# A change to a kernel

A Trainium2 kernel in Tile. Each change is traced through the code before it is run; then its result is given, and at the end why.

## The inputs

From the reference program:

~~~python
D_MODEL = 1024
BATCH = 1
SEQ = 256
DEPTH = 2
CHUNK = 64
Q_BLOCK = 128
P_DIM = 256
MLA_HEADS = 8
MLA_NOPE = 64
MLA_ROPE = 32
MLA_V = 64
Q_LORA = 256
KV_LORA = 256
ROPE_BASE = 10000.0
SB_HEADS = 8
SB_DIM = 64
FOX_HEADS = 16
FOX_DIM = 64
D_FF = ((-(-8 * D_MODEL // 3)) + 255) // 256 * 256
DEEPNORM_ALPHA = (2.0 * DEPTH) ** 0.25
DEEPNORM_BETA = (8.0 * DEPTH) ** -0.25
N_EVEN = (DEPTH + 1) // 2
N_ODD = DEPTH // 2
IN_A = Q_LORA + KV_LORA + MLA_ROPE
IN_B = 3 * SB_HEADS * SB_DIM
IN_C = 3 * FOX_HEADS * FOX_DIM + FOX_HEADS
MIX_A = MLA_HEADS * MLA_V + SB_HEADS * SB_DIM
MIX_C = FOX_HEADS * FOX_DIM
DEPTH_2 = 1
D_MIX = D_MODEL
RET_HEADS = 4
RET_DK = 128
RET_DV = 128
RET_CHUNK = 128
NSA_HEADS = 8
NSA_KV_GROUPS = 2
NSA_HPG = NSA_HEADS // NSA_KV_GROUPS
NSA_DH = 64
CMP_LEN = 32
CMP_STRIDE = 16
CMP_HID = 256
SEL_BLOCK = 64
SEL_TOPN = 16
WINDOW = 512
FORCED_SCORE = 1e9
ROPE_THETA = 10000.0
PEER_HEADS = 8
PEER_NKEYS = 128
PEER_TOPK = 16
PEER_DQ = 256
def setup_inputs(seed=0):
    out = dict(first_inputs(seed))
    for name, value in second_inputs(seed + 1).items():
        if name != "x":
            out[name + "_2"] = value
    return out
def setup_inputs(seed=0):
    import zlib
    import numpy as np
    out = dict(_drawn_inputs(seed))
    spreads = {}
    factors = {'a_q_norm': 8.0,
     'a_kv_norm': 8.0,
     'ple_b_gate': 8.0,
     'b_ada_2': 3.448,
     'g_norm_mix_2': 8.0,
     'pe_cmp_k_2': 8.0,
     'pe_cmp_v_2': 8.0,
     'w_cmp_k1_2': 3.569,
     'b_cmp_k1_2': 8.0,
     'w_cmp_k2_2': 3.546,
     'b_cmp_v1_2': 40.966,
     'g_norm_ffn_2': 7.647,
     'g_norm_final_2': 7.789}
    for name, (base, spread) in spreads.items():
        noise = np.random.default_rng([zlib.crc32(name.encode()), seed]).standard_normal(out[name].shape)
        drawn = base * np.exp(spread * noise) if base else spread * noise
        out[name] = __import__('jax').numpy.asarray(drawn.astype(out[name].dtype))
    for name, factor in factors.items():
        out[name] = (out[name] * factor).astype(out[name].dtype)
    return out
~~~

## The kernel

This version passes the check below. Parts that the changes do not touch are left out, as marked.

~~~python
import math
from contextlib import ExitStack
import numpy as np
import concourse.bass as bass
import concourse.tile as tile
from concourse import mybir
from concourse.ap import dram_disjoint_views
F32 = mybir.dt.float32
F32R = mybir.dt.float32r
BF = mybir.dt.bfloat16
U32 = mybir.dt.uint32
I32 = mybir.dt.int32
AF = mybir.ActivationFunctionType
ALU = mybir.AluOpType
AX = mybir.AxisListType
PSUM = bass.MemoryType.PSUM
DRAM = bass.MemoryType.DRAM
NEG = -1e30
# ... lines 19 to 25 stand in the diff
DFF = 2816
NF = DFF // 128
W2C = [4, 4, 4, 4, 4, 2]
A_GROUPS = [352, 352, 352]
C_GROUPS = [400, 384, 256]
M_GROUPS = [384, 408, 512, 512, 512, 512, 512]
VEC = {}
_n = 0
for _k, _w in (("ln1g0", 8), ("ln1b0", 8), ("ln2g0", 8), ("ln2b0", 8), ("ln1g1", 8), ("ln1b1", 8),
               ("ln2g1", 8), ("ln2b1", 8), ("qn", 2), ("kvn", 2), ("gmix", 8), ("gffn", 8),
               ("bada", 48), ("c", 8), ("pek", 16), ("pev", 16)):
    VEC[_k] = (_n, _w)
    _n += _w
NVEC = _n
ROWS = ["ln1g0", "ln1b0", "ln2g0", "ln2b0", "pleb0", "ln1g1", "ln1b1", "ln2g1", "ln2b1", "pleb1",
        "bga1", "bga2", "gfin", "misc"]
CON = {}
CON_W = {}
for _c, _items in (("conP", (("ident", 128), ("ones", 128), ("iota", 128))),
                   ("con0", (("chunk", 128), ("pastT", 128), ("past01", 128), ("negtri", 128), ("mlatab", 256),
                             ("mlac", 64), ("mlas", 64))),
                   ("con1", (("causal", 128), ("cumu", 256), ("foxab", 4))),
                   ("conM", (("causal2", 128), ("retc", 256), ("rets", 256), ("nsac", 128), ("nsas", 128),
                             ("dmat", 1024), ("cmask", 32), ("csel", 8), ("cblk", 512), ("fold", 32)))):
    _n = 0
    for _k, _w in _items:
        CON[_k] = (_c, _n, _w)
        _n += _w
    CON_W[_c] = _n
def constants():
    f = np.float32
    out = {c: np.zeros((128, n), f) for c, n in CON_W.items()}
    def put(k, a):
        c, o, w = CON[k]
        a = np.asarray(a, f)
        out[c][:a.shape[0], o:o + w] = a.reshape(a.shape[0], w)
    i = np.arange(128)
    put("ident", np.eye(128))
    put("ones", np.ones((128, 128)))
    for k in ("causal", "causal2"):
        put(k, np.where(i[None, :] <= i[:, None], 0.0, NEG))
    put("chunk", np.where(i[None, :] // 64 <= i[:, None] // 64, 0.0, NEG))
    past = i[:, None] < i[None, :]
    put("pastT", np.where(past, 0.0, NEG))
    put("past01", past)
    put("negtri", -(i[:, None] >= i[None, :]).astype(f))
    put("cumu", np.arange(128)[:, None] <= np.arange(256)[None, :])
    def rope(dim):
        inv = (1.0 / (f(10000.0) ** (np.arange(0, dim, 2, dtype=f) / f(dim)))).astype(f)
        ang = (np.arange(256, dtype=f)[:, None] * inv[None, :]).astype(f)
        return np.cos(ang), np.sin(ang)
    def tok(a):
        return a.reshape(2, 128, -1).transpose(1, 0, 2)
    c, s = rope(32)
    put("mlac", tok(np.concatenate([c, c], 1)))
    put("mlas", tok(np.concatenate([-s, s], 1)))
    put("mlatab", np.concatenate([np.ones((64, 256)), c.T, c.T, -s.T, s.T], 0))
    c, s = rope(128)
    put("retc", tok(np.concatenate([c, c], 1)))
    put("rets", tok(np.concatenate([-s, s], 1)))
    c, s = rope(64)
    put("nsac", tok(np.concatenate([c, c], 1)))
    put("nsas", tok(np.concatenate([-s, s], 1)))
    dm = np.zeros((128, 4, 256))
    d = np.arange(256)[None, :] - np.arange(128)[:, None]
    for h in range(4):
        lg = np.log1p(-(2.0 ** (-5.0 - h)))
        dm[:, h] = np.where(d >= 0, np.exp(np.where(d >= 0, d, 0) * lg), 0.0) * 128.0 ** -0.5
    put("dmat", dm)
    put("iota", np.broadcast_to(i, (128, 128)))
    ab = np.zeros((32, 4))
    ab[0::2] = [0.0, 1.0, -8.0, 0.0]
    ab[1::2] = [8.0, 0.0, 0.0, 1.0]
    put("foxab", ab)
    t = np.arange(256).reshape(2, 128).T
    n = np.arange(16)
    cm = np.where((16 * n + 31 <= t[:, :, None]) & (n < 15), 0.0, NEG)
    put("cmask", cm)
    put("fold", i[:, None] % 32 == np.arange(32)[None, :])
    put("csel", i[:, None] // 16 == np.arange(8)[None, :])
# ... lines 106 to 124 left out
def prep(z):
# ... lines 126 to 157 left out
    for l in range(2):
# ... lines 159 to 162 left out
        for h in range(2):
            k = 0
            for i, n in enumerate(W2C):
# ... lines 166 to 178 left out
    for i, a in enumerate([np.concatenate([kc, ks, kw], 1), np.concatenate([vc, vs, vw, gt.reshape(D, 24)], 1), nq, rq, rk, rv, rg]):
# ... lines 180 to 191 left out
    o["up"] = np.ascontiguousarray(z["peer_up_2"][0])
# ... lines 193 to 199 left out
        for nm in ("ln1", "ln2"):
# ... lines 201 to 213 left out
        for nm in ("ln1", "ln2"):
# ... lines 215 to 227 left out
def build(tc, nc, I, out, dbg=None):
    P = 128
    es = ExitStack()
    cp = es.enter_context(tc.tile_pool(name="cp", bufs=1))
    wp = es.enter_context(tc.tile_pool(name="wp", bufs=1))
    xp = es.enter_context(tc.tile_pool(name="xp", bufs=2))
# ... lines 234 to 237 left out
    def nm(s):
        cnt[0] += 1
        return f"{s}_{cnt[0]}"
    def acc():
        return ps.tile([P, 512], F32, tag="acc", name=nm("acc"))
    def mt():
        return ps.tile([P, 512], F32, tag="mt", name=nm("mt"))
# ... lines 245 to 259 left out
    ga = cp.tile([P, 2, D], F32, name="ga")
# ... lines 261 to 265 left out
    def load(src, n, part, lo_eng=None, before=None, behind=None):
# ... lines 267 to 274 left out
        for o in range(0, n, part):
            hi = wp.tile([P, 1024], F32R, tag="wh", name=nm("wh"), bufs=4)
            lo = wp.tile([P, 1024], F32R, tag="wl", name=nm("wl"), bufs=4)
            eng = dve if lo_eng is None else lo_eng[(o // part) % len(lo_eng)]
            i = act.copy(hi[:, :part], r[:, o:o + part])
            j = eng.tensor_sub(lo[:, :part], r[:, o:o + part], hi[:, :part].bitcast(F32))
# ... lines 281 to 290 left out
    class Ordered:
        def __init__(self, eng, on):
            self.eng, self.on, self.last = eng, on, None
        def __getattr__(self, name):
            f = getattr(self.eng, name)
            def issue(*args, **kw):
                inst = f(*args, **kw)
                if self.on:
                    after(inst, self.last)
                self.last = inst
# ... lines 301 to 312 left out
    def mm3(o, lh, ll, rh, rl, first, last):
        mm(o, lh, rh, start=first, stop=False)
        mm(o, lh, rl, start=False, stop=False)
        mm(o, ll, rh, start=False, stop=last)
# ... lines 317 to 320 left out
        if dbg is not None and key in dbg:
# ... lines 322 to 330 left out
    def csl(half):
        return slice(half * 512, (half + 1) * 512)
# ... lines 333 to 337 left out
    def token_major(T, srcs, widths_kc, n, cb, K=8, hook=None, tail=0, before=None, lo_eng=None, behind=None,
                    between=None):
        banks = [acc(), acc()]
        last = []
        k = 0
        for src, kc in zip(srcs, widths_kc):
            for h, l in load(src, kc * n, 2 * n, lo_eng, None if k else before, behind):
                for kk in range(2):
# ... lines 346 to 348 left out
                    if k >= K - tail:
                        last.append((k, h[:, s], l[:, s]))
# ... lines 351 to 354 left out
        for tt in range(2):
            if tt and between:
                between()
            for k, h, l in last:
# ... lines 359 to 375 left out
        after(act.activation(r, var, AF.Sqrt, bias=eps, scale=scale), prev)
        dve.reciprocal(r, r)
        return r
    def transposed(src, g=None, b=None, between=None):
        T = T_tiles(range(4))
        ms = [mt().rearrange("p (k t) -> p k t", k=2) for _ in range(4)]
        for tt in range(2):
# ... lines 383 to 387 left out
        if g is None:
            for j in range(4):
                T["last"] = put_hl(*T[j], ms[j])
            return T
        for j0 in (0, 2):
# ... lines 393 to 404 left out
            for j, t in zip((j0, j0 + 1), ts):
                if j:
                    T["last"] = put_hl(*T[j], t)
        return T
    def halves_T(src, g=None, b=None):
        T = T_tiles(range(4))
        ms = []
        def half(tt):
            if not ms:
                ms.extend(mt().rearrange("p (k t) -> p k t", k=2) for _ in range(4))
# ... lines 415 to 417 left out
            for j in range(4):
# ... lines 419 to 430 left out
                T["last", tt] = T["last"] = put_hl(h, l, t)
# ... lines 432 to 435 left out
    def layer_norm(r, grow, brow, between=None):
        parts = (slice(0, 384), slice(384, 768))
        rest = slice(768, D)
        for tt in range(2):
            st = sp.tile([P, 2, 6], F32, tag="st", name=nm("st"), bufs=2)
            mv = sp.tile([P, 3], F32, tag="mv", name=nm("mv"))
            for hh in range(2):
                dve.bn_stats(st[:, hh], r[:, tt, csl(hh)])
# ... lines 444 to 458 left out
        for half in range(2):
# ... lines 460 to 463 left out
    def new_x():
        return xp.tile([P, 2, D], F32, tag="x", name=nm("x"))
    def residual(x, r):
        def cb(tt, half, b):
            dve.scalar_tensor_tensor(r[:, tt, csl(half)], x[:, tt, csl(half)], ROOT2, b, op0=ALU.mult, op1=ALU.add)
        return cb
    def logits(q, k, mask, rows=128):
        banks = [mt(), mt()]
# ... lines 472 to 487 left out
    def transposeP(pt):
        outs = []
        for j in range(2):
            m = mt()
# ... lines 492 to 527 left out
    def act_set(i, prev=None):
        prev = prev or act.last
# ... lines 530 to 559 left out
    def ada_sum(g, a):
        br = row("bga1" if g == 2 else "bga2") if g in (2, 5) else None
        for hh in range(2):
            m = acc()
            if br is not None:
                mm(m, C("ones"), a[:, csl(hh)], start=True, stop=True)
                ada["adds"].append((ga[:, g // 3, csl(hh)], m, br[:, csl(hh)]))
# ... lines 567 to 573 left out
    def square_sum(x, tt, half):
        sq = sp.tile([P, 512], BF, tag="sqd", name=nm("sqd"), bufs=1)
        act.activation(sq, x[:, tt, csl(half)], AF.Square, accum_out=sqs[:, tt, half:half + 1])
    def rms_rows(x, xn, tt):
# ... lines 578 to 580 left out
        rooted = act.last
        i = dve.tensor_scalar(xn[:, tt, csl(0)], x[:, tt, csl(0)], rs, None, op0=ALU.mult)
        act.activation(xn[:, tt, csl(1)], x[:, tt, csl(1)], AF.Copy, scale=rs)
# ... lines 584 to 592 left out
    def ple_proj(half):
        (h, lo), (wh, wl) = ple["x"], ple["w"]
        for tt in range(2):
            b = acc()
            for k in range(2):
                mm3(b, h[:, k, tsl(tt)], lo[:, k, tsl(tt)], wh[:, csl(k)], wl[:, csl(k)], k == 0, k == 1)
            after(act.copy(ple["out"][:, tt, csl(half)], b), normed[0])
    def ffn_ple(x, l, ada_ids, gb):
        with tc.tile_pool(name=f"ff{l}", bufs=1) as fp:
# ... lines 602 to 605 left out
            ada["gate"] = T["last"]
# ... lines 607 to 619 left out
            r = new_x()
# ... lines 621 to 636 left out
            r2 = new_x()
            mark = ple["mark"] = {}
            def cbp(tt, half, b):
                t = fp.tile([P, 512], F32, tag="plet", name=nm("plet"), bufs=2)
                mark["b", tt] = dve.tensor_add(t, b, br[:, csl(half)])
# ... lines 642 to 644 left out
                dve.tensor_mul(t, t, pr[:, tt, csl(half)])
                mark["x", tt] = dve.tensor_add(r2[:, tt, csl(half)], t, r[:, tt, csl(half)])
# ... lines 647 to 652 left out
            halves(T, f"pg_{l}", cbp, between=lambda: half_T(1),
                   behind=[(None, normed[2])] * 2 + [(None, T["last", 0])] * 2)
# ... lines 655 to 662 left out
    x = new_x()
    identb = cp.tile([P, P], BF, name="identb")
    sc = cp.tile([P, 8], F32, name="sc")
    def load_x_T(j):
        s = csl(j)
# ... lines 668 to 676 left out
    with tc.tile_pool(name="a0", bufs=1) as hp:
# ... lines 678 to 689 left out
        with tc.tile_pool(name="a0p", bufs=1) as pp0:
# ... lines 691 to 717 left out
            def small_T(xn, g, tag):
                m = mt().rearrange("p (k t) -> p k t", k=2)
# ... lines 720 to 742 left out
            mkr = mt()
# ... lines 744 to 767 left out
        with tc.tile_pool(name="a0a", bufs=2) as ap:
# ... lines 769 to 783 left out
            def sb_z(m, j, a, last):
                q, k = QK[j][a * 64:(a + 1) * 64, 0], QK[j][a * 64:(a + 1) * 64, 1]
                mm(m[:, 0:256], k[:, 0:128], q, start=True, stop=last)
                mm(m[:, 256:384], k[:, 128:256], q[:, 128:256], start=last, stop=last)
            def sb_soft(j):
                SBS[j] = []
                ms = [mt(), mt()]
# ... lines 791 to 803 left out
            def sb_att(j):
                ATT[j] = []
                for a in range(2):
                    s = SBS[j][a]
                    m2 = mt()
# ... lines 809 to 835 left out
            r = new_x()
# ... lines 837 to 844 left out
    with tc.tile_pool(name="a1", bufs=1) as hp:
# ... lines 846 to 868 left out
        def rest_T():
            ada_sum(*ada["late"].pop(0))
            half_T(1)
            ada_adds(T["last"])
# ... lines 873 to 875 left out
        m = mt()[:32]
# ... lines 877 to 913 left out
        r = new_x()
# ... lines 915 to 926 left out
    def make(eng, first=None):
# ... lines 928 to 935 left out
        after(eng.tensor_sub(lo, r, hi.bitcast(F32)), first)
# ... lines 937 to 940 left out
    with tc.tile_pool(name="a2", bufs=1) as hp:
# ... lines 942 to 949 left out
        def rope_tm(b, nh, d, cc, s_):
            A = hp.tile([P, 512], F32, tag="ropeA", name=nm("rA"), bufs=2)[:, :nh * d].rearrange("p (h d) -> p h d", h=nh)
# ... lines 952 to 954 left out
            dve.tensor_mul(A, bv, cc[:, None, :].to_broadcast([P, nh, d]))
            dve.tensor_mul(Bt[:, :, :hd], bv[:, :, hd:], s_[:, None, :hd].to_broadcast([P, nh, hd]))
            dve.tensor_mul(Bt[:, :, hd:], bv[:, :, :hd], s_[:, None, hd:].to_broadcast([P, nh, hd]))
            return A, Bt
# ... lines 959 to 966 left out
        def cbm0(tt, b):
            A, Bt = rope_tm(b, 6, 64, ctab("nsac", tt), ctab("nsas", tt))
            for d in range(2):
                pool_.tensor_add(kvc[:, 0, tt, :, d], A[:, 0:2], Bt[:, 0:2])
            pool_.tensor_add(ksw[:, tt].rearrange("p a (g d) -> p (a g) d", g=2), A[:, 2:6], Bt[:, 2:6])
# ... lines 972 to 976 left out
        def cbm2(tt, b):
            A, Bt = rope_tm(b, 8, 64, ctab("nsac", tt), ctab("nsas", tt))
            pool_.tensor_add(nqr[:, tt].rearrange("p (h d) -> p h d", h=8), A, Bt)
        def cbm3(tt, b):
            act.activation(sg[:, tt], b, AF.Silu)
        def cbrope(dst):
            def f(tt, b):
                A, Bt = rope_tm(b, 4, 128, ctab("retc", tt), ctab("rets", tt))
                pool_.tensor_add(dst[:, tt].rearrange("p (h d) -> p h d", h=4), A, Bt)
# ... lines 986 to 988 left out
        def tr4(dst, srcs):
            m = mt()
            for i, s in enumerate(srcs):
# ... lines 992 to 1000 left out
        def blocks(n):
            c2 = hp.tile([P, 2, 256], F32, tag="c2", name=nm("c2"))
            m = mt().rearrange("p (g t) -> p g t", g=2)
# ... lines 1004 to 1023 left out
        def hidden_sum(n):
            four = hp.tile([P, 256], F32, tag="hid4", name=nm("hid4"))
            act.copy(four, HID[n])
            b = mt()[:32, :256]
# ... lines 1028 to 1033 left out
        def compressed_T(n):
            hid = HID[n]
            hidT = hp.tile([P, 2, 128], F32, tag="hidT", name=nm("hidT"))
            m = mt()
# ... lines 1038 to 1043 left out
        def compressed(n):
# ... lines 1045 to 1047 left out
            m = mt()
# ... lines 1049 to 1063 left out
        def cmp_logits(tt):
            m = mt()[:, :128]
# ... lines 1066 to 1083 left out
        def cmp_T():
            m = mt()
# ... lines 1086 to 1104 left out
        py = []
# ... lines 1106 to 1111 left out
        def ret_scores(h_):
            m = mt()
# ... lines 1114 to 1141 left out
        def ret_out(y):
            oT.update(T_tiles((2, 3)))
            for j2 in range(2):
                m = mt()
# ... lines 1146 to 1173 left out
            return f
        def first():
            compressed(1)
            PT = transposeP(PS.pop(0))
            cmp_logits(0)
            cmp_logits(1)
            nsa_logits(1)
            nsa_pv(0, PT)
        group8(T, "m_g3", 512, cbrope(rqk[0]), hook={1: lambda: (compressed(0), compressed_T(1)), 2: first, 6: step(1, cmp_T)})
        group8(T, "m_g4", 512, cbrope(rqk[1]), hook={2: step(2), 4: lambda: ret_T(0), 6: step(3)})
        group8(T, "m_g5", 512, cbv, hook={2: step(4), 4: lambda: ret_T(1), 6: step(5)})
        def scores(*hs):
            return lambda: [ret_scores(h) for h in hs]
        group8(T, "m_g6", 512, cbm3, hook={2: scores(0, 1), 4: step(6), 6: scores(2, 3)})
        py += [acc(), acc()]
        for h_ in range(4):
            ret_pv(h_)
        y = ret_norm()
        step(7)()
        xm = new_x()
        act_set(3)
        def cbo(tt, half, b):
            t = hp.tile([P, 512], F32, tag="ropeA", name=nm("mo"), bufs=2)
            mark["b", tt] = dve.tensor_mul(t, b, ga[:, 0, csl(half)])
            mark["x", tt] = dve.tensor_add(xm[:, tt, csl(half)], t, x[:, tt, csl(half)])
            square_sum(xm, tt, half)
            if half:
                mark["n", tt], _ = rms_rows(xm, x, tt)
        halves(oT, "m_out", cbo, hook={4: lambda: ret_out(y)})
    dump("x4", xm)
    for first in (mark["x", 0], mark["n", 0]):
        make(dve, first)
    T = transposed(x, am[:, 1], modT[:, 2], between=lambda: ada_sum(5, last_ada[0]))
    ada_adds(T["last"])
    x = xm
    pp = es.enter_context(tc.tile_pool(name="pp", bufs=1))
    NE, NA = 64, 24
    cnt_b = []
    store = {}
    nxt = [0]
    spare = []
    def block(n=512):
        return pp.tile([P, 516], F32, tag="A", name=nm("A"), bufs=NA)[:, :n]
    def quarters(A):
        return A.rearrange("p (q w) -> p q w", q=4)[:, :, 0:128]
    def keep(e, home=None):
        if NA0 <= e < NB0:
            store[e] = home if home is not None else block(516)
            return quarters(store[e])
        store[e] = home[:, 0:512] if home is not None else spare.pop(0) if spare else block()
        return store[e].rearrange("p (q w) -> p q w", q=4)
    def feed(eng, lag):
        while order and freed and freed[0] <= now[0] - lag:
            freed.pop(0)
            make(eng)
    def down_steps():
        A, b = keep(TURN[nxt[0]]), acc()
        nxt[0] += 1
        for a in range(2):
            h, l = made.pop(0)
            for k in range(8):
                xh, xl = T[k // 2]
                mm3(b[:, a * 256:(a + 1) * 256], h[:, tsl(k)], l[:, tsl(k)], xh[:, k % 2], xl[:, k % 2], k == 0, k == 7)
                if k == 7:
                    freed.append(now[0])
                    if a:
                        act.activation(A, b.rearrange("p (q w) -> p q w", q=4), AF.Gelu_apprx_tanh)
                yield
    run = [None, 0]
    def fill(n, eng, lag):
        now[0] += 1
        feed(eng, lag)
        for _ in range(n):
            if run[1] == 0:
                if nxt[0] == NST:
                    return
                run[:] = [down_steps(), 16]
            next(run[0])
            run[1] -= 1
    def more_down(w=None):
# ... lines 1254 to 1260 stand in the diff
    with tc.tile_pool(name="rp", bufs=1) as rp:
        sk = [block() for _ in range(4)]
        for i, s in enumerate(sk):
            nc.sync.dma_start(s, I["sk"][:, csl(i)])
        idx = rp.tile([P, 2, 16, 8, 4], BF, name="idxf")
        vals = block().rearrange("p (a h s k) -> p a h s k", a=2, h=8, s=2)
        tv = rp.tile([P, 8, 16], F32, name="tv")
        tj = rp.tile([P, 8, 16], U32, name="tj")
        iu = block().bitcast(U32).rearrange("p (a h s k) -> p a h s k", a=2, h=8, s=2)
        slotw = rp.tile([P, P], F32, name="slotw")
        slotb = rp.tile([P, 2, P, 4], BF, name="slotb")
        slotp = rp.tile([P, P, 3, 4], BF, name="slotp")
        iota1 = rp.tile([P, P], BF, name="iota1")
        iota4 = rp.tile([P, 16, 4], BF, name="iota4")
        oh2 = xp.tile([P, 2, 16, 128], BF, tag="x", name="oh2")
        cand = xp.tile([P, 8, 112], F32, tag="row", name="cand", bufs=2)
        L2 = xp.tile([P, 2, 8, P], BF, tag="row", name="L2", bufs=2)
        def top16(rows):
            for v, vout, iout in rows:
                dve.max(vout[:, 0:8], v)
            for v, vout, iout in rows:
                dve.max_index(iout[:, 0:8], vout[:, 0:8], v)
            for v, vout, iout in rows:
                dve.match_replace(v, vout[:, 0:8], v, -3e38)
            for v, vout, iout in rows:
                dve.max(vout[:, 8:16], v)
            for v, vout, iout in rows:
                dve.max_index(iout[:, 8:16], vout[:, 8:16], v)
        def query(c, w):
            q = block()
            act.copy(q, feat_pair(T, w=w, by_k=c == 0))
            return q.rearrange("p (a t) -> p a t", a=2)
        def scores(c, q):
            m = mt()
            for tt in range(2):
                for p_ in range(2):
                    mm(m[:, tsl(tt * 2 + p_)], q[:, p_, tsl(tt)], sk[c // 2][:, tsl(2 * (c % 2) + p_)], start=True, stop=True)
            S = block()
            act.copy(S, m)
            return S.rearrange("p (a b n) -> p a b n", a=2, b=2)
        def key_rows(c, S):
            return [(S[:, tt, p_], vals[:, tt, c, p_], iu[:, tt, c, p_]) for tt in range(2) for p_ in range(2)]
        def pair_rows(tt, c, n=1):
            v, o = vals[:, tt, c:c + n], cand[:, c:c + n]
            dve.tensor_add(o[:, :, 0:64].rearrange("p h (a b) -> p h a b", a=4),
                           v[:, :, 0, 0:4, None].to_broadcast([P, n, 4, 16]),
                           v[:, :, 1, None, :].to_broadcast([P, n, 4, 16]))
            dve.tensor_add(o[:, :, 64:112].rearrange("p h (a b) -> p h a b", a=12),
                           v[:, :, 0, 4:16, None].to_broadcast([P, n, 12, 4]),
                           v[:, :, 1, None, 0:4].to_broadcast([P, n, 12, 4]))
            return [(cand[:, i], tv[:, i], tj[:, i]) for i in range(c, c + n)]
        def slots(tt):
            for p_ in range(2):
                act.copy(idx[:, p_], iu[:, tt, :, p_].rearrange("p h r -> p r h")[:, :, :, None].to_broadcast([P, 16, 8, 4]))
            ev = block()[:, 0:384].rearrange("p (a h k) -> p a h k", a=3, h=8)
            w = ev[:, 2]
            fill(8, dve, 1)
            dve.tensor_sub(w, tv, tv[:, :, 0:1].to_broadcast([P, 8, 16]))
            act.activation(w, w, AF.Exp)
            ab_ = block().bitcast(U32).rearrange("p (a n) -> p a n", a=4)
            abf = rp.tile([P, 5, 128], BF, tag="abf", name=nm("abf"))
            j = tj.rearrange("p h k -> p (h k)")
            for i, (n, op) in enumerate(((4, ALU.logical_shift_right), (2, ALU.logical_shift_right),
                                         (15, ALU.bitwise_and), (3, ALU.bitwise_and))):
                dve.tensor_scalar(ab_[:, i], j, n, None, op0=op)
            dve.tensor_copy(abf[:, 0:4], ab_)
            far = abf[:, 4]
            dve.tensor_scalar(far, abf[:, 0], 4.0, None, op0=ALU.is_ge)
            dve.tensor_scalar(abf[:, 1], abf[:, 1], -12.0, None, op0=ALU.add)
            dve.tensor_sub(abf[:, 1::2], abf[:, 1::2], abf[:, 0:4:2])
            dve.tensor_mul(abf[:, 1::2], abf[:, 1::2], far[:, None, :].to_broadcast([P, 2, 128]))
            dve.tensor_add(abf[:, 0:4:2], abf[:, 0:4:2], abf[:, 1::2])
            fill(6, dve, 1)
            ohs = []
            for p_ in range(2):
                oh = oh2[:, p_]
                dve.tensor_tensor(oh.rearrange("p r (a b) -> p r a b", b=4),
                                  abf[:, 2 * p_].rearrange("p (a b) -> p a b", b=4)[:, None].to_broadcast([P, 16, 32, 4]),
                                  iota4[:, :, None, :].to_broadcast([P, 16, 32, 4]), op=ALU.is_equal)
                oh4 = oh.rearrange("p r (h k d) -> p (r h) k d", h=8, d=4)
# ... lines 1341 to 1351 left out
            for p_, oh in enumerate(ohs):
                dve.tensor_add(ev[:, p_].rearrange("p h k -> p (h k)"), oh[:, 0], oh[:, 1])
            return ev
        def slots_T(tt, ev):
            m = mt()
# ... lines 1357 to 1366 left out
        def gen_chunk(ch):
            stg = rp.tile([P, P, 16], F32, tag="stg", name=nm("stg"), bufs=2)
            for q8 in range(2):
# ... lines 1370 to 1376 left out
                for q4 in range(2):
# ... lines 1378 to 1382 left out
                    m = mt()
                    for i in range(4):
# ... lines 1385 to 1387 left out
                        mm(cnt_b[0][:, ch // 8 * NJ:(ch // 8 + 1) * NJ], R[:, 4 * q4 + i], L[:, 4 * q4 + i, 2 * NA0:2 * NB0],
# ... lines 1389 to 1393 left out
        for _ in range(2):
            make(dve, T["last"])
# ... lines 1396 to 1412 left out
        for tt in range(2):
# ... lines 1414 to 1434 left out
    dve.on = False
    mp_ = es.enter_context(tc.tile_pool(name="mp", bufs=2))
    W = 257
    Pd = nc.dram_tensor("Pd", (NJ * P, W), F32, kind="Internal").ap()
    Pv = dram_disjoint_views(Pd, NJ)
    wk = xp.tile([P, 1024], F32, tag="row", name="wk", bufs=2)
    Mf, uf = wk[:, 0:2 * NJ].bitcast(BF), wk[:, 784:784 + NJ].bitcast(BF)
    M = Mf.rearrange("p (c j) -> p c j", c=4)
    totf = wk[:NJ, 224:480].bitcast(BF)
    totb = totf.rearrange("p (c t) -> p c t", c=4)
    pr = wk[:, 224:224 + 4 * NJ]
    posi = wk[:, 672:672 + NJ].bitcast(U32)
    u2 = uf.rearrange("p (b j) -> p b j", b=2)
    few = wk[:, 784:792]
# ... lines 1449 to 1451 left out
    pool_.iota(pid[:, 0:1].bitcast(I32), pattern=[[0, 1]], base=0, channel_multiplier=1)
    act.copy(oneb, C("ones"))
    dve.tensor_copy(pid[:, 1:2], pid[:, 0:1].bitcast(I32))
    dve.tensor_scalar(tri, C("iota"), pid[:, 1:2], None, op0=ALU.is_gt)
    dve.tensor_scalar(uf, cnt_b[0][:, 0:2 * NJ], 0.5, None, op0=ALU.is_gt)
    dve.tensor_mul(M[:, 1], u2[:, 0], u2[:, 1])
    dve.tensor_sub(M[:, 0:3:2], u2, M[:, 1, None, :].to_broadcast([P, 2, NJ]))
    dve.tensor_sub(M[:, 3], oneb[:, :NJ], u2[:, 0])
    dve.tensor_sub(M[:, 3], M[:, 3], M[:, 2])
    b = mt()
    for c in range(4):
        mm(b[:NJ, tsl(c)], M[:, c], oneb, start=c == 0, stop=c == 3)
    act.copy(totf, b[:NJ])
# ... lines 1465 to 1468 left out
    def load_gates():
        if groups:
            g = groups.pop(0)
            gates[g] = mp_.tile([P, 2048], F32, tag="sg", name=nm("G"), bufs=3).rearrange("p (c e t) -> p c e t", c=16, e=8)
            nc.sync.dma_start(gates[g], Gd[:, :, 8 * g:8 * g + 8, :].rearrange("c p e t -> p c e t"))
    def weigh(e):
        G, A = gates[e // 4], store[e]
        free = not NA0 <= e < NB0
        for a in range(2):
            i = 2 * e + a
            g = G[:, :, i % 8].rearrange("p (b c) t -> p b c t", b=2)
            o = A.rearrange("p (q w) -> p q w", q=4)[:, 2 * a:2 * a + 2, 0:128].rearrange("p b (c t) -> p b c t", c=8)
            dve.tensor_mul(o, o, g)
            if not free:
                pool_.iota(A[:, 258 * a + 128:258 * a + 129].bitcast(I32), pattern=[[0, 1]], base=i * P,
                           channel_multiplier=1)
        if free:
            return
        for a in range(2):
            j = 2 * (e - NA0) + a
            nc.gpsimd.indirect_dma_start(Pv[j], bass.IndirectOffsetOnAxis(ap=posi[:, j:j + 1], axis=0),
                                         A[:, 258 * a:258 * a + W], None)
        store.pop(e)
    def hl_pair():
        return (mp_.tile([P, 2, 256], F32R, tag="ph", name=nm("ph")),
                mp_.tile([P, 2, 256], F32R, tag="pl", name=nm("pl")))
    def parts(r, used=(0, 1)):
        ws = {}
        for a in used:
            h = wp.tile([P, 1024], F32R, tag="wh", name=nm("wh"), bufs=4)
            l = wp.tile([P, 1024], F32R, tag="wl", name=nm("wl"), bufs=4)
            put_hl(h, l, r[:, a * 1024:(a + 1) * 1024])
            ws[a] = (h, l)
        return ws
    def up(banks, ph, pl, u, a, tt, half, first, last):
        mm3(banks[tt][half], ph[:, a, tsl(tt)], pl[:, a, tsl(tt)], u[a][0][:, csl(half)], u[a][1][:, csl(half)],
            first, last)
    def static_parts(e):
        ph, pl = hl_pair()
        put_hl(ph, pl, store.pop(e).rearrange("p (a t) -> p a t", a=2))
        r = wp.tile([P, 2048], F32, tag="wr", name=nm("wr"), bufs=4)
        nc.sync.dma_start(r.rearrange("p (a d) -> p a d", a=2),
                          I["up"][2 * e * P:(2 * e + 2) * P].rearrange("(a p) d -> p a d", a=2))
        return ph, pl, parts(r)
    def static_up(e, ph, pl, u, first=False):
        for a in range(2):
            for tt in range(2):
                for half in range(2):
                    up(upb, ph, pl, u, a, tt, half, first and a == 0, False)
    def row_parts(i, used):
        tts = set(used[0]) | set(used[1])
        tiles = [a for a in range(2) if used[a]]
        o, n = (0, W) if len(tts) == 2 else (128 * min(tts), 129)
        Pc = block(516).rearrange("p (a w) -> p a w", a=2)
        a0, a1 = tiles[0], tiles[-1] + 1
        nc.sync.dma_start(Pc[:, a0:a1, o:o + n],
                          Pd[(2 * i + a0) * P:(2 * i + a1) * P, o:o + n].rearrange("(a p) w -> p a w", p=P))
        if i % 7 < 3:
            r = mp_.tile([P, 2048], F32, tag="sg", name=nm("wr"), bufs=3)
        else:
            r = wp.tile([P, 2048], F32, tag="wr", name=nm("wr"), bufs=4)
        for a in tiles:
            nc.gpsimd.indirect_dma_start(r[:, a * 1024:(a + 1) * 1024], None, I["up"],
                                         bass.IndirectOffsetOnAxis(ap=Pc[:, a, 128:129].bitcast(U32), axis=0))
        ph, pl = hl_pair()
        b0, b1 = min(tts), max(tts) + 1
        v = Pc.rearrange("p a (b w) -> p a b w", b=2)[:, a0:a1, b0:b1, 0:128]
        put_hl(*(x.rearrange("p a (b t) -> p a b t", b=2)[:, a0:a1, b0:b1] for x in (ph, pl)), v)
        return ph, pl, parts(r, tiles)
    def row_up(i, used):
        ph, pl, u = row_parts(i, used)
        for a in range(2):
            for tt in used[a]:
                for half in range(2):
                    up(upb, ph, pl, u, a, tt, half, False, False)
    w29 = load(I["dn"][TURN[nxt[0]]], 2048, 1024)
    b = mt()
    mm(b[:, :4 * NJ], tri, Mf, start=True, stop=False)
    for c in range(4):
        o = b[:, c * NJ:(c + 1) * NJ]
        mm(o, totb[:, c], tri[:NJ, :NJ], start=False, stop=False)
        for c_ in range(c):
            mm(o, totb[:, c_], oneb[:NJ, :NJ], start=False, stop=False)
        mm(b[:, 4 * NJ + c:4 * NJ + c + 1], totb[:, c], oneb[:NJ, 0:1], start=False, stop=c == 3)
    dve.tensor_mul(pr, Mf, b[:, :4 * NJ])
    dve.tensor_add(pr[:, 0:2 * NJ], pr[:, 0:2 * NJ], pr[:, 2 * NJ:4 * NJ])
    dve.tensor_add(posi, pr[:, 0:NJ], pr[:, NJ:2 * NJ])
# ... lines 1556 to 1566 stand in the diff
    def blocks_of(j):
        return [tt for tt, t in ((0, j < T0), (1, T1 <= j < T2)) if t]
    early = {6: 4, 12: 5, 19: 0}
    dve.on = True
    last, total, steps = 0, len(work), NB0 - nxt[0] + 1
    for k in range(NE - nxt[0]):
        more_down(None if k else w29)
        while work and work[0] < max(nxt[0] - 1, NST) and total - len(work) < (k + 1) * total // steps:
            weigh(work.pop(0))
            if len(work) % 4 == 2:
                load_gates()
        if k in early:
            e = early[k]
            static_up(e, *static_parts(e), first=k == min(early))
    while work:
        weigh(work.pop(0))
    dve.on = False
    for e in (1, 2, 3):
        static_up(e, *static_parts(e))
    order_ = [(i, (blocks_of(2 * i), blocks_of(2 * i + 1))) for i in range(NJ // 2)]
    two = [x for x in order_ if len(x[1][0]) + len(x[1][1]) == 4]
    one = [x for x in order_ if 0 < len(x[1][0]) + len(x[1][1]) < 4]
    one = [x for xs in zip(one[:len(one) // 2], one[len(one) // 2:]) for x in xs] + one[2 * (len(one) // 2):]
    seq = []
    while two or one:
        if two:
            seq.append(two.pop(0))
        if one:
            seq.append(one.pop(0))
    rest = list(range(NB0, NE - 1))
    gap = len(seq) // (len(rest) + 1)
    for n, q in enumerate(seq):
        row_up(*q)
        if rest and n % gap == gap - 1:
# ... lines 1601 to 1631 stand in the diff
                up(upb, ph, pl, u, a, tt, half, False, a == 1)
            s = csl(half)
            dve.tensor_mul(xf[:, tt, s], upb[tt][half], ga[:, 1, s])
            dve.tensor_add(xf[:, tt, s], xf[:, tt, s], x[:, tt, s])
            square_sum(xf, tt, half)
        ss = sp.tile([P, 1], F32, tag="ss", name=nm("ss"))
        dve.tensor_add(ss, sqs[:, tt, 0:1], sqs[:, tt, 1:2])
        rs = rstd_of(ss, eps6, 1.0 / D, [P, 1])
        for half in range(2):
            s = csl(half)
            dve.tensor_mul(xg[:, tt, s], xf[:, tt, s], gfin[:, s])
            if half:
                act.activation(xg[:, tt, s], xg[:, tt, s], AF.Copy, scale=rs)
            else:
                dve.tensor_scalar(xg[:, tt, s], xg[:, tt, s], rs, None, op0=ALU.mult)
            (nc.scalar if half else nc.sync).dma_start(out[tt, :, s], xg[:, tt, s])
    es.close()
def kernel(**inputs):
    import concourse.bacc as _bacc
    from concourse.bass_utils import run_bass_kernel_spmd as _run
    arrays = prep(inputs)
    nc = _bacc.Bacc("TRN2", target_bir_lowering=False, num_devices=1)
    ins = {k: nc.dram_tensor(k, v.shape, mybir.dt.from_np(v.dtype), kind="ExternalInput").ap() for k, v in arrays.items()}
    out = nc.dram_tensor("out_dram", (2, 128, D), F32, kind="ExternalOutput").ap()
    with tile.TileContext(nc) as tc:
        build(tc, nc, ins, out)
    r = _run(nc, [arrays], core_ids=[0])
    return r.results[0]["out_dram"].reshape(1, 256, D)
~~~

## The check

Each version is built for the chip and then run in the instruction-level simulator with its race detector on. The run must end, and the outputs must be finite and agree with the reference within bounds. A version can fail by a data race, a semaphore race, a deadlock, NaN or inf, wrong values, a read of memory that it has not written, or a refusal by the build. The simulator fills memory that was never written with NaN and refuses most reads of bytes that still belong to an earlier tile. Tile gives a tile its slot at its first write; tiles of one tag take their slots in the order in which the code first writes them, while other ready work may be reordered; a deadlock over slots is found when the kernel is built. The race detector takes semaphore waits and drains, with what follows from them, as order. Queue order serves between TensorE's matmuls and transposes, except in the row-tile case below; on another engine it does not order a compute instruction's write after an earlier compute instruction's read, whatever the distance. It also counts as data races, when nothing orders them, two engines on one PSUM bank and 32-partition quadrant, reads included; two matmuls from different row tiles of one tiling mode into one bank and quadrant; and two Pool instructions in which different Q7 cores both read or both write the same 16 partitions, the cores being counted from each operand's start partition. A wait on an engine's compute instruction covers its earlier compute instructions. Most reads of SBUF or PSUM bytes last written under another tensor's name are refused, padding included.

## Change 1, to the kernel above

~~~diff
--- before.py
+++ after.py
@@ -19,7 +19,8 @@
 TAIL = 8
 NST, NA0, NB0 = 28, 6, 62
 NJ = 2 * (NB0 - NA0)
-T0, T1, T2 = 71, 24, 96
+T0, T1, T2 = 69, 24, 94
+T0M, T2M = 72, 97
 TURN = list(range(NA0, NST)) + list(range(NA0)) + list(range(NST, 64))
 ROOT2 = 4.0 ** 0.25
 D = 1024
@@ -1254,7 +1255,7 @@
         e = TURN[nxt[0]]
         nxt[0] += 1
         w = w or load(I["dn"][e], 2048, 1024)
-        A = keep(e, mp_.tile([P, 516], F32, tag="B", name=nm("B"), bufs=2) if e >= 30 and e % 8 >= 6 else None)
+        A = keep(e, mp_.tile([P, 516], F32, tag="B", name=nm("B"), bufs=2) if e in (30, 31, 62, 63) else None)
         act.activation(A, feat_pair(T, bank=mt, w=w).rearrange("p (q w) -> p q w", q=4), AF.Gelu_apprx_tanh)
     Gd = dr.tile([16, P, P, 16], F32, name="Gd")
     dve.on = True
@@ -1556,11 +1557,13 @@
     dve.tensor_copy(few[:, 0:4], b[:, 4 * NJ:4 * NJ + 4])
     dve.tensor_add(few[:, 1:2], few[:, 1:2], few[:, 0:1])
     dve.tensor_add(few[:, 2:3], few[:, 2:3], few[:, 1:2])
-    for i, (n, op) in enumerate(((T1, ALU.is_lt), (T0, ALU.is_gt), (T2, ALU.is_gt))):
-        dve.tensor_scalar(few[:, i:i + 1], few[:, i:i + 1], 128.0 * n, None, op0=op)
+    for o, i, n, op in ((3, 1, T0, ALU.is_gt), (4, 2, T2, ALU.is_gt), (0, 0, T1, ALU.is_lt), (1, 1, T0M, ALU.is_gt),
+                        (2, 2, T2M, ALU.is_gt)):
+        dve.tensor_scalar(few[:, o:o + 1], few[:, i:i + 1], 128.0 * n, None, op0=op)
+    flags = few[:, 5:7].bitcast(I32)
+    dve.tensor_add(flags[:, 0:1], few[:, 3:4], few[:, 4:5])
     dve.tensor_add(few[:, 0:1], few[:, 0:1], few[:, 1:2])
-    flag = few[:, 4:5].bitcast(I32)
-    dve.tensor_add(flag, few[:, 0:1], few[:, 2:3])
+    dve.tensor_add(flags[:, 1:2], few[:, 0:1], few[:, 2:3])
     for _ in range(2):
         load_gates()
     upb = [[acc(), acc()], [acc(), acc()]]
@@ -1601,31 +1604,39 @@
             static_up(rest[0], *static_parts(rest.pop(0)))
     e = NE - 1
     ph, pl, u = static_parts(e)
-    v = nc.values_load(flag[0:1, 0:1])
     engines = (pe, dve, act, pool_)
-    for eng in engines:
-        eng.last = None
-    with tc.If(v > 0, preferred_fallthrough_block=False):
-        more = [[mt(), mt()], [mt(), mt()]]
-        out_of = [(i, [[tt for tt in range(2) if tt not in blocks_of(2 * i + a)] for a in range(2)]) for i in range(NJ // 2)]
+    def left_out(flag, covered, asked):
+        need = lambda j: [tt for tt in asked(j) if tt not in covered(j)]
+        out_of = [(i, [need(2 * i), need(2 * i + 1)]) for i in range(NJ // 2)]
         out_of = [(i, used) for i, used in out_of if used[0] or used[1]]
         todo = [[(i, a) for i, used in out_of for a in range(2) if tt in used[a]] for tt in range(2)]
-        for i, used in out_of:
-            ph_, pl_, u_ = row_parts(i, used)
-            for a in range(2):
-                for tt in used[a]:
-                    for half in range(2):
-                        up(more, ph_, pl_, u_, a, tt, half, (i, a) == todo[tt][0], (i, a) == todo[tt][-1])
-        for tt in range(2):
-            for half in range(2):
-                t = block()
-                dve.tensor_mul(t, more[tt][half], ga[:, 1, csl(half)])
-                dve.tensor_add(x[:, tt, csl(half)], x[:, tt, csl(half)], t)
-    for eng in engines:
-        eng.last = None
+        v = nc.values_load(flag)
+        for eng in engines:
+            eng.last = None
+        with tc.If(v > 0, preferred_fallthrough_block=False):
+            more = [[mt(), mt()], [mt(), mt()]]
+            for i, used in out_of:
+                ph_, pl_, u_ = row_parts(i, used)
+                for a in range(2):
+                    for tt in used[a]:
+                        for half in range(2):
+                            up(more, ph_, pl_, u_, a, tt, half, (i, a) == todo[tt][0], (i, a) == todo[tt][-1])
+            for tt in range(2):
+                for half in range(2):
+                    t = block()
+                    dve.tensor_mul(t, more[tt][half], ga[:, 1, csl(half)])
+                    dve.tensor_add(x[:, tt, csl(half)], x[:, tt, csl(half)], t)
+        for eng in engines:
+            eng.last = None
+    def wider(j):
+        return [tt for tt, t in ((0, j < T0M), (1, T1 <= j < T2M)) if t]
+    left_out(flags[0:1, 0:1], blocks_of, wider)
+    left_out(flags[0:1, 1:2], wider, lambda j: [0, 1])
     gfin = row("gfin")
+    dve.on = True
     act_set(3)
-    xf, xg = new_x(), new_x()
+    xf = new_x()
+    xg = xf
     for tt in range(2):
         for half in range(2):
             for a in range(2):
~~~

### Trace

1. The diff, hunk by hunk.
- Constants: T0 71 to 69, T2 96 to 94. New T0M = 72, T2M = 97. T1 stays 24.
- `more_down`: tag "B" (bufs=2) now serves e in (30, 31, 62, 63). Blocks 38, 39, 46, 47, 54, 55 go to `block(516)`, tag "A" (bufs 24).
- `few`: five compares, columns 3 and 4 as results, and `flags = few[:, 5:7]` as I32.
- The single `If` becomes `left_out`, called twice. It touches four "mt" banks, row tiles, `x` and two `values_load` calls.
- Tail: `dve.on = True`, and `xg = xf` instead of a second "x" tile.

2. Shapes of the rerouted blocks. For e=38, `keep` meets `NA0 <= e < NB0` with home None, so it calls `block(516)` and returns `quarters(...)`, four 129-wide quarters cut to 128. That is the geometry of a B tile. `weigh` puts the index at columns 128 and 386 and scatters `258 * a` for W=257 columns, that is 0..256 and 258..514. Columns 257 and 515 are never read. For 62 and 63, `home[:, 0:512]` is unchanged. No unwritten column is read.

3. Slots of tag A. Does adding six blocks make a cycle? The name `w29` suggests nxt = 29 at the loop, but the definition of `work` and the source of `spare` are left out. Take `work` as 0..63, which fits the test `len(work) % 4 == 2`. Then steps = 62-29+1 = 34, and in the steps counted here floor(64(k+1)/34) blocks are weighed by the end of step k.
- With 6..28 in A (23 tiles), k=0 brings e=29: 24 live.
- k=1 and 2 go to B. k=3 brings e=32 and needs one release; `weigh(6)` comes in the same step and does not read e=32. This is identical before and after.
- k=9 brings e=38: 23+10-2 = 31 asked for, 16 weighed earlier, 10 of them at or above 6, so 21 live.
- k=20: 42 asked for, 37 weighed, 31 less the two in B gives 29 released, so 13 live.

The new A demand arrives after the pressure has eased. In B, 38 formerly had to wait for 30's scatter; now the next B tile after 31 is 62, at k=33, and 30 is weighed around k=16. The change removes a stall. The exact number of spares is unseen, but three more A tiles at k=9 would still fit.

4. DVE order in that loop: `dve.on` is True. The lo subtractions in `load` for step k come before the weighs of step k, and a weigh depends only on blocks below `nxt[0]-1`. No DVE instruction must wait for a later one through A. Closed.

5. The `few` columns. The copy fills 0:4 with n0, n1, n2 and n3; the adds make column 1 = n0+n1 and column 2 = n0+n1+n2. The compares run in this order:
- col 3 = (n01 > 128·69)
- col 4 = (n012 > 128·94)
- col 0 = (n0 < 128·24)
- col 1 = (n01 > 128·72)
- col 2 = (n012 > 128·97)

Are columns 1 and 2 overwritten before columns 3 and 4 read them? No: the tuple (3, 1, ...) and the tuple (4, 2, ...) come first. flags[0] = col 3 + col 4; flags[1] = col 0 + col 1 + col 2. Column 4 is written before its read, and columns 5 and 6 are written before the loads. `few` is `wk[:, 784:792]`, so flags are words 789 and 790, inside the old `uf` span 784:896. `uf`'s reads in `M` are earlier, and the accesses are in the one tile `wk`, so Tile orders them. The neighbours are dependent DVE operations; the Trainium skill's vector page says the DRAIN does not make a same-engine read-after-write safe, and here Tile emits the semaphores.

6. Do the flags cover what the static pass omits? Class order is tt0 only, both, tt1 only, neither. tt0 needs positions below n01, tt1 needs n0..n012. The static pass does tt0 j<69 and tt1 24≤j<94.
- Call 1, `wider` minus `blocks_of`: tt0 69..71, tt1 94..96.
- Call 2, both minus `wider`: tt0 72..111, tt1 0..23 and 97..111.

The union is complete with no tile twice. If flag 1 is set by n01 > 128·72 or n012 > 128·97, flag 0 is set too. If it is set only by n0 < 128·24 with flag 0 clear, then n01 ≤ 128·69 and n012 ≤ 128·94, so the tiles of call 1 hold no needed rows. No contribution is lost.

7. Static sequence with the new counts. i=34: `blocks_of(68)` = [0,1], `blocks_of(69)` = [1], so 3 entries. i=46: ([1],[1]). i=47: empty and filtered. `two` = i 12..33, 22 items. `one` = i 0..11, 34, 35..46, 25 items. The zip covers 24 and the slice adds the last. seq is 47 long, gap = 47//2 = 23, and n=22 takes block 62. `rest` is emptied, so the product of 62 is not lost.

8. Inside call 1, the first trip: i=34, used = ([], [0]). tts={0}, tiles=[1], (o,n) = (0,129), a0=1, a1=2. Pd row tile 69 is read into Pc[:, 1:2, 0:129]; the index is Pc[:, 1, 128:129]; v is b 0:1, w 0:128. All are written. i=47: ([1],[1]), o=128, n=129, so the index at 128 and data 129..256 are loaded. Last: i=48, ([1],[]), tile 96. todo[0] runs from (34,1) to (35,1), todo[1] from (47,0) to (48,0), so each of the four banks gets a start and a stop. In call 2, todo[1] starts at (0,0) and todo[0] at (36,0); i=48 gives ([0],[0,1]). Banks are separate per tt and half, so one group's first_mm cannot clear another's bits, as the Trainium skill's PSUM page would have it within one bank.

9. Space and slots in the two branches. Block 63 holds one of the two "ph" and "pl" slots and two of four "wh" and "wl". Trip by trip, each row trip needs one and at most two, and releases them after its matmuls; whether the branch as a whole may start beside block 63's slots is not counted here. `upb` keeps four acc banks; `more` takes four mt tiles, freed by the multiplications. Call 2 repeats this after call 1. The old branch had the same peak.

10. Control flow: `eng.last = None` is set before and after each `If`, so no order edge of `Ordered` reaches into a branch. `v` is loaded after the previous branch closes, from `wk`, which the branch does not write. The branch adds in place to `x`, read after; a skipped branch leaves `x` valid and nobody reads `more` outside.

11. Tail in one tile. xf takes a "x" slot while `xm` lives; `oh2` is dead. `square_sum` on ScalarE reads xf[tt, half], then `dve.tensor_mul(xg, xf, gfin)` overwrites the same bytes. Is that write ordered? Both name one tile, so Tile records WAR. The sum in `sqs` was taken from the unscaled value, and rs is computed from it before the scale. Half 1: DVE multiply, ScalarE Copy in place, then DMA: RAW each. Nothing later writes the same bytes of xf. Exact same-address in-place work is not the shifted overlap that the vector page warns of.

12. `dve.on = True` at the tail: the chain follows program order. With two "x" tiles, xg's write at tt=0 would have waited for x's last read at tt=1, a cycle under this order; `xg = xf` removes that wait. sq, ss and the rs tiles reuse slots in program order only. Closed.

13. Weighing: no fault stands. The riskiest new access is the in-place overwrite of xf after `square_sum`, closed by both naming the same tile. The next is slot demand on A, closed by the count of 21 at k=9, with some left-out lines behind it. The forecast is that the version passes.

Verdict before the run: it passes the check (chance of passing: 86 in 100).

### Result

The version passed the check. It also gave the right result on a Trainium2 chip.

## Why change 1 passed

A near version deadlocked:

~~~text
DeadlockException: Deadlock detected!
Tile x_2960_19141 (needed by I-19167, InstTensorTensor from kernel.py::298) is waiting for a slot of tag 'x' of pool 'xp' (bufs=2); all of that tag's slots are held by x_1435_8588, x_2959_19140.
If the tiles on a line above must be live at the same time, raise bufs= for their tag or give some of them another tag.
  line 1666, in kernel: with tile.TileContext(nc) as tc:
~~~

From that version to this one:

~~~diff
--- before.py
+++ after.py
@@ -1636,5 +1636,6 @@
     dve.on = True
     act_set(3)
-    xf, xg = new_x(), new_x()
+    xf = new_x()
+    xg = xf
     for tt in range(2):
         for half in range(2):
~~~

The easiest place to break was the tail, where the change sets `dve.on = True` while tag "x" of `xp` has two slots. `xm`, now named `x`, is still read by `dve.tensor_add(xf[:, tt, s], xf[:, tt, s], x[:, tt, s])` in the pass for tt=1. `xf` holds the other slot until its values have been used.

With `xf, xg = new_x(), new_x()`, the first write of `xg`, `dve.tensor_mul(xg[:, tt, s], xf[:, tt, s], gfin[:, s])` at tt=0, needs a third slot. `Ordered` puts each DVE instruction after the previous one, so `x`'s last reads at tt=1 come behind that write, and neither can go first.

The message fits. An `InstTensorTensor` needs x_2960, while x_1435 and x_2959 hold both slots. The numbers 2959 and 2960 follow each other, as the names from `xf, xg = new_x(), new_x()` do, so x_2960 is `xg` and x_2959 is `xf`; x_1435 is the older `xm`. The differing line `xg = xf` removes the third tile. The passing kernel before the change had two new tiles too, but `dve.on = False` was in force at the tail, so the tt=1 reads could be scheduled before the `xg` write.

In-place scaling keeps the values: `square_sum` and the multiply name one tile, so Tile orders them, and `rs` comes from the unscaled sums. The deciding rule is the slot count in the code, confirmed by the message.

The trace in hindsight. The forecast was right. Step 12 decided it: it named the wait of `xg`'s write at tt=0 for `x`'s read at tt=1, which is the near version's deadlock. Step 11 closed the in-place write. The recount agrees: 25 + 22 = 47 sequence entries and gap 23; tiles 69..71 and 94..96 in the first call; flags at words 789 and 790; and, with `work` taken as 0..63, 31 - 10 = 21 live A tiles at k=9. Steps 3 and 4 rest on a guess, "Take `work` as 0..63", and on the unseen `spare`, so their slot counts were not proven. Step 9 rests on the left-out PSUM pool lines. The pass settles that no slot cycle exists there; it does not confirm the guessed order.

To carry over. When a change turns on program order for an engine, count the slots of each tag that the engine first writes in that stretch, and check whether the read that frees a slot stands later in the same ordered chain.
